# A change to a kernel

A Trainium2 kernel in raw Bass. Each change is traced through the code before it is run; then its result is given, and at the end why.

## The inputs

From the reference program:

~~~python
D_MODEL = 1024
BATCH = 1
SEQ = 1024
DEPTH = 1
HEAD_DIM = 64
SB_HEADS = 8
SB_WIDTH = SB_HEADS * HEAD_DIM
CONV_GROUPS = 4
CONV_WIDTH_CH = CONV_GROUPS * HEAD_DIM
MEM_HEADS = 4
MEM_WIDTH = MEM_HEADS * HEAD_DIM
MIX_WIDTH = SB_WIDTH + CONV_WIDTH_CH + MEM_WIDTH
N_MEM = 256
CONV_K = 3
SB_BLOCK = 128
EPS = 1e-6
SPLIT_POINTS = [
    SB_WIDTH,
    2 * SB_WIDTH,
    3 * SB_WIDTH,
    3 * SB_WIDTH + CONV_WIDTH_CH,
    3 * SB_WIDTH + 2 * CONV_WIDTH_CH,
    3 * SB_WIDTH + 3 * CONV_WIDTH_CH,
    3 * SB_WIDTH + 3 * CONV_WIDTH_CH + MEM_WIDTH,
]
PROJ_WIDTH = 3 * SB_WIDTH + 3 * CONV_WIDTH_CH + MEM_WIDTH + MIX_WIDTH
_first_inputs = first_inputs
_narrow_inputs = first_inputs
GRID_W = 64
CTX_LEN = 256
N_Q_HEADS = 8
N_KV_HEADS = 2
Q_GROUP = N_Q_HEADS // N_KV_HEADS
ATT_Q_W = N_Q_HEADS * HEAD_DIM
ATT_KV_W = N_KV_HEADS * HEAD_DIM
Q_BLOCK = 128
ROPE_THETA = 10000.0
ROPE_AXIS_DIM = HEAD_DIM // 2
HY_W = D_MODEL // 4
HY_ORDER = 2
HY_SHORT = 3
def setup_inputs(seed=0):
    out = dict(first_inputs(seed))
    for name, value in second_inputs(seed + 1).items():
        if name != "x":
            out[name + "_2"] = value
    for name, value in third_inputs(seed + 2).items():
        if name != "x":
            out[name + "_3"] = value
    return out
def setup_inputs(seed=0):
    import zlib
    import numpy as np
    out = dict(_drawn_inputs(seed))
    spreads = {}
    factors = {'ctx_2': 8.0,
     'c_ctx_2': 4.371,
     'norm1_g_2': 7.047,
     'norm2_g_2': 7.163,
     'q_gain_2': 8.0,
     'k_gain_2': 8.0,
     'hy_short_b_2': 8.0,
     'hy_f_b1_2': 7.163,
     'hy_f_b2_2': 6.294,
     'hy_f_freq_2': 8.0}
    for name, (base, spread) in spreads.items():
        noise = np.random.default_rng([zlib.crc32(name.encode()), seed]).standard_normal(out[name].shape)
        drawn = base * np.exp(spread * noise) if base else spread * noise
        out[name] = jnp.asarray(drawn.astype(out[name].dtype))
    for name, factor in factors.items():
        out[name] = (out[name] * factor).astype(out[name].dtype)
    return out
~~~

## The kernel

This version passes the check below. Parts that the changes do not touch are left out, as marked.

~~~python
from contextlib import ExitStack
import numpy as np
import concourse.bass as bass
from concourse import mybir
from concourse.bass import ds
F32 = mybir.dt.float32
I32 = mybir.dt.int32
U32 = mybir.dt.uint32
ALU = mybir.AluOpType
ACT = mybir.ActivationFunctionType
AX = mybir.AxisListType
P = 128
T = 1024
HALF = 512
# ... lines 15 to 32 left out
    def sb(self, name, shape, dt=F32):
        return self.ctx.enter_context(self.nc.sbuf_tensor(f"{self.name}_{name}", shape, dt))
    def ps(self, name, shape):
        return self.ctx.enter_context(self.nc.psum_tensor(f"{self.name}_{name}", shape, F32))
    def sem(self, name):
        self.sems.append(self.nc.alloc_semaphore(f"{self.name}_{name}"))
        return self.sems[-1]
    def block(self):
        return self.ctx.enter_context(self.nc.Block())
# ... lines 42 to 67 left out
        out_sb = [ph.sb(f"out{s}", [P, tokens]) for s in range(2)]
# ... lines 69 to 77 left out
        block = ph.block()
# ... lines 79 to 193 left out
def stream_gemm_phase(nc, name, w_dram, act_dram, out_dram):
    KC, N = act_dram.shape[0] // P, w_dram.shape[1]
    NT = N // P
    RING = 4
# ... lines 198 to 202 left out
        out_sb = [ph.sb(f"out{n}", [P, T]) for n in range(NT)]
        acc = [[ph.ps(f"acc{n}{h}", [P, HALF]) for h in range(2)] for n in range(NT)]
        loaded = [ph.sem(f"loaded{r}") for r in range(RING)]
        hi_ready, w_lo_ready = ph.sem("hi_ready"), ph.sem("w_lo_ready")
        x_lo_ready = [ph.sem(f"x_lo_ready{h}") for h in range(2)]
        summed, copied, stored = ph.sem("summed"), ph.sem("copied"), ph.sem("stored")
        block = ph.block()
# ... lines 210 to 238 left out
        def _(pool):
            for c in range(KC):
                r, s = c % RING, c % 2
                pool.wait_ge(hi_ready, 2 * c + 2)
                nc.gpsimd.tensor_tensor(x_part[s][1][:, HALF:T], x_sb[r][:, HALF:T], x_part[s][0][:, HALF:T].bitcast(F32),
                                        ALU.subtract).then_inc(x_lo_ready[1], 1)
# ... lines 245 to 258 left out
        def _(act):
            act.wait_ge(summed, KC)
            for n in range(NT):
                for h in range(2):
                    nc.scalar.activation(out_sb[n][:, h * HALF:(h + 1) * HALF], acc[n][h][:, :], ACT.Copy).then_inc(copied, 1)
def transpose_phase(nc, name, ident, src_dram, dst, tokens):
    KC = src_dram.shape[1] // P
    NB = KC // 4
# ... lines 267 to 269 left out
        turned = [[ph.ps(f"turned{s}{b}", [P, 4, P]) for b in range(NB)] for s in range(2)]
        rows_loaded = [ph.sem(f"rows_loaded{s}") for s in range(2)]
        turned_ready = [ph.sem(f"turned_ready{s}") for s in range(2)]
        copied = [ph.sem(f"copied{s}") for s in range(2)]
        block = ph.block()
# ... lines 275 to 306 left out
def norm_phase(nc, name, sum_matrix, src, dst, groups, g_vecs, tokens=T, scale_cols=None, shift_cols=None, src_dram=None,
               store_dram=None, eps=EPS, bound=ALU.add):
    chunks = [c for g, _ in groups for c in g]
    KC = len(chunks)
# ... lines 311 to 316 left out
        inv = [ph.sb(f"inv{s}", [P, HALF]) for s in range(2)]
        sums = [ph.ps(f"sums{s}", [P, HALF]) for s in range(2)]
# ... lines 319 to 321 left out
        ln_ready, inv_ready, scaled, shifted = ph.sem("ln_ready"), ph.sem("inv_ready"), ph.sem("scaled"), ph.sem("shifted")
        stored = ph.sem("stored")
        block = ph.block()
# ... lines 325 to 432 left out
def attend_phase(nc, name, ident, n_heads, parts, v_src, out_dram, out_row0, dv, nk, scale, causal_mask=None):
    NQ, NB = T // P, nk // P
# ... lines 435 to 440 left out
    with Phase(nc, name) as ph:
# ... lines 442 to 450 left out
        probs = [ph.sb(f"probs{b}", [P, nk]) for b in range(2)]
        probsT = [ph.sb(f"probsT{b}", [P, NB, P]) for b in range(2)]
        out_sb = [ph.sb(f"out{s}", [P, T]) for s in range(2)]
        top, neg_top = [ph.sb(f"top{b}", [P, 1]) for b in range(2)], [ph.sb(f"neg_top{b}", [P, 1]) for b in range(2)]
        total, inv = [ph.sb(f"total{b}", [P, 1]) for b in range(2)], [ph.sb(f"inv{b}", [P, 1]) for b in range(2)]
        NSB = -(-nk // HALF)
        SB = 2 if 3 * NSB + 2 <= 8 else 1
        scores = [ph.ps(f"scores{b}", [P, NSB * HALF]) for b in range(SB)]
        turned = ph.ps("turned", [P, NSB * 4, P])
        o_ps = [ph.ps(f"o{h}", [P, HALF]) for h in range(2)]
        loaded = [ph.sem(f"loaded{s}") for s in range(2)]
        v_turned, v_ready = ph.sem("v_turned"), ph.sem("v_ready")
        scores_ready, top_ready, neg_ready = ph.sem("scores_ready"), ph.sem("top_ready"), ph.sem("neg_ready")
        probs_ready, inv_ready, divided = ph.sem("probs_ready"), ph.sem("inv_ready"), ph.sem("divided")
        turned_ready, turned_copied, o_ready = ph.sem("turned_ready"), ph.sem("turned_copied"), ph.sem("o_ready")
        o_copied, stored = ph.sem("o_copied"), [ph.sem(f"stored{s}") for s in range(2)]
        zeroed = ph.sem("zeroed")
        v_turns = [0] if v_one else [0, NQ - 1]
        block = ph.block()
# ... lines 470 to 488 left out
        def _(pe):
            if any(narrow):
                pe.wait_ge(zeroed, 2 * sum(narrow))
            with pe.Fori(0, pairs) as pair:
# ... lines 493 to 518 left out
                def turn(j):
# ... lines 520 to 523 left out
                    if j in v_turns:
                        pe.wait_ge(v_ready, pair * len(v_turns) + (v_turns.index(j) + 1))
                    for b in range(blocks(i)):
                        tr = nc.tensor.transpose(turned[:, b, :], probs[j % 2][:, b * P:(b + 1) * P], ident[:, :])
                    tr.then_inc(turned_ready, 1)
                def product(j):
# ... lines 530 to 533 left out
                    for b in range(blocks(i)):
                        mm = nc.tensor.matmul(o_ps[i // 4][0:dv, (i % 4) * P:(i % 4 + 1) * P], v_sb[s][:, b, v0(s):v0(s) + dv],
                                              probsT[j % 2][:, b, :], start=(b == 0), stop=(b == blocks(i) - 1))
                    mm.then_inc(o_ready, 1)
# ... lines 538 to 546 left out
        def _(dve):
            with dve.Fori(0, pairs) as pair:
                def inverse(j):
                    dve.wait_ge(probs_ready, pair * TILES + (j + 1))
                    nc.vector.reciprocal(inv[j % 2][:, :], total[j % 2][:, :]).then_inc(inv_ready, 1)
                def maximum(j):
                    s, i = tiles[j]
                    if i == 0 and (s == 0 or not v_one):
                        dve.wait_ge(v_turned, pair * len(v_turns) + (s + 1))
                        nc.vector.tensor_copy(v_sb[s][:, :, :], turned[:, 0:NB, :]).then_inc(v_ready, 1)
                    dve.wait_ge(scores_ready, pair * TILES + (j + 1))
                    nc.vector.reduce_max(top[j % 2][:, :], scores[j % SB][:, 0:blocks(i) * P], AX.X).then_inc(top_ready, 1)
                    dve.wait_ge(top_ready, pair * TILES + (j + 1))
                    nc.vector.tensor_scalar(neg_top[j % 2][:, :], top[j % 2][:, :], -scale, None, ALU.mult).then_inc(neg_ready, 1)
                def copy(j):
                    s, i = tiles[j]
                    dve.wait_ge(turned_ready, pair * TILES + (j + 1))
                    if j >= 2:
                        dve.wait_ge(o_ready, pair * TILES + (j - 1))
                    nc.vector.tensor_copy(probsT[j % 2][:, 0:blocks(i), :], turned[:, 0:blocks(i), :]).then_inc(turned_copied, 1)
# ... lines 567 to 574 left out
        def _(act):
            for s in range(2):
                act.sem_inc(stored[s], 16)
            with act.Fori(0, pairs) as pair:
                def leave(g):
                    s, h = g // 2, g % 2
                    act.wait_ge(o_ready, pair * TILES + 4 * (g + 1))
                    if h == 0:
                        act.wait_ge(stored[s], pair * 16 + 16)
                    nc.scalar.activation(out_sb[s][0:dv, h * HALF:(h + 1) * HALF], o_ps[h][0:dv, :], ACT.Copy).then_inc(o_copied, 1)
                    if h == 1:
                        act.wait_ge(o_copied, pair * 4 + (g + 1))
                        act.dma_start(out_dram[ds((pair * 2 + s) * dv + out_row0, dv), :], out_sb[s][0:dv, :]).then_inc(stored[s], 16)
                for j in range(TILES + 2):
                    if j < TILES:
                        act.wait_ge(neg_ready, pair * TILES + (j + 1))
                        if j >= 2:
                            act.wait_ge(turned_ready, pair * TILES + (j - 1))
                        n = blocks(tiles[j][1]) * P
                        nc.scalar.activation(probs[j % 2][:, 0:n], scores[j % SB][:, 0:n], ACT.Exp, bias=neg_top[j % 2][:, :],
                                             scale=scale, accum_out=total[j % 2][:, :]).then_inc(probs_ready, 1)
                        act.wait_ge(inv_ready, pair * TILES + (j + 1))
                        nc.scalar.activation(probs[j % 2][:, 0:n], probs[j % 2][:, 0:n], ACT.Copy,
                                             scale=inv[j % 2][:, :]).then_inc(divided, 1)
                    if j >= 5 and (j - 5) % 4 == 0:
                        leave((j - 5) // 4)
            for s in range(2):
                act.wait_ge(stored[s], 16 * pairs + 16)
        @block.gpsimd
        def _(pool):
            for n in range(len(parts)):
                if narrow[n]:
# ... lines 607 to 612 stand in the diff
    steps = [(g, kt) for g, (s, h) in enumerate(groups) for kt in reversed(range(4 * h + 4))]
    NS = len(steps)
    ends = [max(j for j in range(NS) if steps[j][0] == g) for g in range(4)]
    def col0(j):
        g, kt = steps[j]
        return max(0, kt - 4 * groups[g][1]) * P
    def diagonal(j):
        g, kt = steps[j]
        return kt >= 4 * groups[g][1]
    def first(j):
        return j == 0 or steps[j - 1][0] != steps[j][0]
    diagonals = [sum(diagonal(x) for x in range(j + 1)) for j in range(NS)]
    with Phase(nc, name) as ph:
# ... lines 626 to 636 left out
        out_sb = [ph.sb(f"out{s}", [64, T]) for s in range(2)]
        z_ps = [ph.ps(f"z{b}", [P, HALF]) for b in range(4)]
        o_ps = [ph.ps(f"o{b}", [64, HALF]) for b in range(2)]
        v_ps = ph.ps("v_turned", [P, T // P, P])
        zeroed, loaded, scaled = ph.sem("zeroed"), ph.sem("loaded"), ph.sem("scaled")
        v_turned, v_ready = ph.sem("v_was_turned"), ph.sem("v_ready")
        z_ready, abs_ready, exp_ready, log_ready = ph.sem("z_ready"), ph.sem("abs_ready"), ph.sem("exp_ready"), ph.sem("log_ready")
        sp_made, sp_ready, later_ready = ph.sem("sp_made"), ph.sem("sp_ready"), ph.sem("later_ready")
        exponent_ready, weights_ready, o_ready = ph.sem("exponent_ready"), ph.sem("weights_ready"), ph.sem("o_ready")
        triangle_ready, hi_ready, parts_ready = ph.sem("triangle_ready"), ph.sem("hi_ready"), ph.sem("parts_ready")
        o_copied, stored = ph.sem("o_copied"), [ph.sem(f"stored{s}") for s in range(2)]
        block = ph.block()
# ... lines 649 to 661 left out
        def _(pool):
# ... lines 663 to 669 left out
            with pool.Fori(0, pairs) as pair:
                for j in range(NS):
                    c0, old = col0(j), P * diagonal(j)
# ... lines 673 to 676 left out
                    if old or first(j):
# ... lines 678 to 680 left out
                        c0 = end
# ... lines 682 to 685 left out
        def _(pe):
            pe.wait_ge(zeroed, 3)
            pe.wait_ge(triangle_ready, 1)
            with pe.Fori(0, pairs) as pair:
                def score(j):
# ... lines 691 to 809 left out
        block = ph.block()
        @block.sync
        def _(sp):
            for dst, src in pairs:
                sp.dma_start(dst, src).then_inc(loaded, 16)
            sp.wait_ge(loaded, 16 * len(pairs))
# ... lines 816 to 818 left out
        taps, bias = ph.sb("taps", [P, n_chunks, 3]), ph.sb("bias", [P, n_chunks])
        z = [ph.sb(f"z{s}", [P, T + 2]) for s in range(2)]
        before = [ph.sb(f"before{s}", [P, T]) for s in range(2)]
        after = [ph.sb(f"after{s}", [P, T]) for s in range(2)]
# ... lines 823 to 825 left out
        stored, done = [ph.sem(f"stored{s}") for s in range(2)], ph.sem("done")
        block = ph.block()
# ... lines 828 to 881 left out
        def _(act):
            with act.Fori(0, n_pairs) as i:
                for s in range(2):
                    act.wait_ge(used[s], i + 1)
                    act.dma_start(out(i * 2 + s), acc[s][:, :]).then_inc(stored[s], 16)
            for s in range(2):
                act.wait_ge(stored[s], 16 * n_pairs + 16)
# ... lines 889 to 895 left out
        block = ph.block()
        @block.sync
        def _(sp):
            for s in range(SLOTS):
                sp.dma_start(gate[s][:, :], gate_rows(s)).then_inc(loaded[s], 16)
            with sp.Fori(1, n_chunks // SLOTS) as i:
                for s in range(SLOTS):
                    sp.wait_ge(used[s], i)
                    sp.dma_start(gate[s][:, :], gate_rows(i * SLOTS + s)).then_inc(loaded[s], 16)
        @block.scalar
        def _(act):
            with act.Fori(0, n_chunks // SLOTS) as i:
                for s in range(SLOTS):
                    act.wait_ge(loaded[s], i * 16 + 16)
                    nc.scalar.activation(sig[s][:, :], gate[s][:, :], ACT.Sigmoid).then_inc(sig_ready[s], 1)
# ... lines 911 to 928 left out
        moved_ready, parts_ready, out_ready, stored = ph.sem("moved_ready"), ph.sem("parts_ready"), ph.sem("out_ready"), ph.sem("stored")
        block = ph.block()
        @block.tensor
        def _(pe):
            for j, (n, c, h) in enumerate(steps):
                if j >= 2:
                    pe.wait_ge(parts_ready, 2 * (j - 1))
                nc.tensor.matmul(moved[j % 2][:, :], rot[:, :], src[:, c, h * HALF:(h + 1) * HALF], start=True,
                                 stop=True).then_inc(moved_ready, 1)
# ... lines 938 to 949 left out
        def _(sp):
            for n in range(len(chunks)):
                sp.wait_ge(out_ready, 2 * n + 2)
                rows = dst_rows[n]
                sp.dma_start(rows, out[n][0:rows.shape[0], :]).then_inc(stored, 16)
            sp.wait_ge(stored, 16 * len(chunks))
# ... lines 956 to 962 left out
        bias = [ph.sb(f"bias{s}", [2, HALF]) for s in range(2)]
        rows = [ph.sb(f"rows{s}", [2, HALF]) for s in range(2)]
        acc = [ph.ps(f"acc{s}", [2, HALF]) for s in range(2)]
        turned = [ph.ps(f"turned{s}", [P, 4, 2]) for s in range(2)]
        cond_loaded, sig_ready, silu_ready = ph.sem("cond_loaded"), ph.sem("sig_ready"), ph.sem("silu_ready")
        loaded, acc_ready = [ph.sem(f"loaded{s}") for s in range(2)], [ph.sem(f"acc_ready{s}") for s in range(2)]
        rows_ready, turned_ready = [ph.sem(f"rows_ready{s}") for s in range(2)], [ph.sem(f"turned_ready{s}") for s in range(2)]
        cols_ready = [ph.sem(f"cols_ready{s}") for s in range(2)]
        block = ph.block()
# ... lines 972 to 987 left out
        def _(act):
            act.wait_ge(cond_loaded, 32)
            nc.scalar.activation(sig[:, :, :], cond[:, :, :], ACT.Sigmoid).then_inc(sig_ready, 1)
# ... lines 991 to 1024 left out
    for _ in range(2):
# ... lines 1026 to 1037 left out
    for part in two_pi_parts():
# ... lines 1039 to 1044 left out
    NT = T // P
# ... lines 1046 to 1060 left out
        block = ph.block()
# ... lines 1062 to 1143 left out
        scaled, prods, ready, stored = ph.sem("scaled"), ph.sem("prods"), ph.sem("ready"), ph.sem("stored")
        block = ph.block()
# ... lines 1146 to 1180 left out
        loaded, summed, ready, stored = ph.sem("loaded"), ph.sem("summed"), ph.sem("ready"), ph.sem("stored")
        block = ph.block()
        @block.sync
        def _(sp):
            for dst, src in ((y, y_rows), (z, z_rows), (g, g_rows)):
                sp.dma_start(dst[:, :, :], src.rearrange("(c p) t -> p c t", p=P)).then_inc(loaded, 16)
            load_columns(sp, dcol[:, :], d_vec, loaded)
            sp.wait_ge(ready, chunks)
            sp.dma_start(out_rows.rearrange("(c p) t -> p c t", p=P), y[:, :, :]).then_inc(stored, 16)
            sp.wait_ge(stored, 16)
# ... lines 1191 to 1201 left out
    spans, at = [], 0
    for rows in branches:
        spans.append((at, at + rows.shape[0] // P))
        at = spans[-1][1]
# ... lines 1206 to 1217 left out
        block = ph.block()
# ... lines 1219 to 1233 left out
        def _(act):
            with act.Fori(0, n_pairs) as i:
                for s in range(2):
                    act.wait_ge(loaded[s], i * (16 * (NBR + 1)) + 16 * (NBR + 1))
                    nc.scalar.activation(gate[s][:, :, :], gate[s][:, :, :], ACT.Sigmoid).then_inc(gate_ready[s], 1)
# ... lines 1239 to 1273 left out
    NT, E = T // P, N_EXPERTS
    with Phase(nc, name) as ph:
        w_sb = ph.sb("w", [P, KD, E])
        top, total, inv = ph.sb("top", [P, NT]), ph.sb("total", [P, NT]), ph.sb("inv", [P, NT])
        affT, work, mask = ph.sb("affT", [E, T]), ph.sb("work", [E, T]), ph.sb("mask", [E, T])
        ones, count, slot = ph.sb("ones", [E, T]), ph.sb("count", [E, T]), ph.sb("slot", [E, T])
# ... lines 1280 to 1283 left out
        turned = [ph.ps(f"turned{b}", [P, 4, P]) for b in range(2)]
        w_loaded, logits_ready, done = ph.sem("w_loaded"), ph.sem("logits_ready"), ph.sem("done")
        exp_ready, aff_ready, affT_ready = ph.sem("exp_ready"), ph.sem("aff_ready"), ph.sem("affT_ready")
        slot_ready, slotT_ready, stored = ph.sem("slot_ready"), ph.sem("slotT_ready"), [ph.sem(f"stored{b}") for b in range(2)]
# ... lines 1288 to 1295 left out
        turned_ready, turned_copied, x_stored = ph.sem("turned_ready"), ph.sem("turned_copied"), ph.sem("x_stored")
        block = ph.block()
# ... lines 1298 to 1395 left out
    E, NT = N_EXPERTS, T // P
    NF = FF // HALF
    NJ = NF // 2
    CH, RING, HIS = 24, 8, 4
# ... lines 1400 to 1414 left out
        turned, x_turned = ph.ps("turned", [P, 4, P]), ph.ps("x_turned", [P, 4, P])
        y_ps = [ph.ps(f"y_ps{h}", [P, HALF]) for h in range(2)]
        loaded = [ph.sem(f"loaded{r}") for r in range(RING)]
        chunks_used, hi_ready = ph.sem("chunks_used"), ph.sem("hi_ready")
        lo_ready = ph.sem("lo_ready")
# ... lines 1420 to 1424 left out
        turned_ready, act_hi_ready, actT_ready = ph.sem("turned_ready"), ph.sem("act_hi_ready"), ph.sem("actT_ready")
        y_ready = ph.sem("y_ready")
        block = ph.block()
# ... lines 1428 to 1520 left out
            def split(e, n):
                act.wait_ge(loaded[n % RING], e * (16 * PER_SLOT) + 16 * (n // RING + 1))
                act.wait_ge(chunks_used, used(e, n - HIS + 1))
                nc.scalar.activation(w_hi[n % HIS][:, :, :], ring[n % RING], ACT.Copy).then_inc(hi_ready, 1)
# ... lines 1525 to 1571 left out
            def split(e, n):
                dve.wait_ge(hi_ready, e * CH + (n + 1))
                nc.vector.tensor_tensor(w_lo[n % HIS][:, :, :], ring[n % RING], w_hi[n % HIS][:, :, :].bitcast(F32),
                                        ALU.subtract).then_inc(lo_ready, 1)
# ... lines 1576 to 1580 left out
            def product(e, f):
                h = f % 2
                dve.wait_ge(sig_ready, e * NF + (f + 1))
                if f >= 2:
                    dve.wait_ge(turned_ready, e * NF + (f - 1))
                nc.vector.tensor_tensor(act_sb[h][:, :], gate_ps[h][:, :], sig[h][:, :], ALU.mult).then_inc(prod_ready, 1)
# ... lines 1587 to 1653 left out
    NT = T // P
    with Phase(nc, name) as ph:
        rows = [ph.sb(f"rows{s}", [P, D]) for s in range(2)]
        turned = [[ph.ps(f"turned{s}{b}", [P, 4, P]) for b in range(2)] for s in range(2)]
        loaded = [ph.sem(f"loaded{s}") for s in range(2)]
        turned_ready, added = ph.sem("turned_ready"), ph.sem("added")
        block = ph.block()
        @block.sync
        def _(sp):
            for t in range(NT):
                if t >= 2:
                    sp.wait_ge(turned_ready, 2 * (t - 1))
                sp.dma_start(rows[t % 2][:, :], src_dram[t * P:(t + 1) * P, :]).then_inc(loaded[t % 2], 16)
# ... lines 1667 to 1678 left out
        def _(dve):
            for t in range(NT):
                for f in range(KD):
                    dve.wait_ge(turned_ready, 2 * t + f // 4 + 1)
                    out = x[:, f, t * P:(t + 1) * P]
                    nc.vector.scalar_tensor_tensor(out=out, in0=turned[t % 2][f // 4][:, f % 4, :], scalar=gain[:, f:f + 1],
                                                   in1=out, op0=ALU.mult, op1=ALU.add).then_inc(added, 1)
# ... lines 1686 to 1690 left out
        block = ph.block()
        @block.sync
        def _(sp):
            sp.dma_start(pos[:, :], positions.to_broadcast([P, T])).then_inc(loaded, 16)
            sp.dma_start(freq[:, :], freq_col).then_inc(loaded, 16)
# ... lines 1696 to 1707 left out
        def _(act):
            for n, out in enumerate((sin, cos)):
                act.wait_ge(done, 3 + 7 * (n + 1))
                nc.scalar.activation(out[:, :], out[:, :], ACT.Sin).then_inc(ready, 1)
            act.wait_ge(ready, 2)
# ... lines 1713 to 1721 left out
        ready, stored = [ph.sem(f"ready{s}") for s in range(SLOTS)], [ph.sem(f"stored{s}") for s in range(SLOTS)]
        block = ph.block()
# ... lines 1724 to 1730 left out
        def _(sp):
            load_columns(sp, mix[:, :], mu, mix_loaded)
            def load(i, s):
                sp.wait_ge(ready[s], i + 1)
                sp.dma_start(p[s][:, 1:], src(i * SLOTS + s)).then_inc(loaded[s], 16)
            turns(sp, load)
# ... lines 1737 to 1753 left out
        def _(act):
            def store(i, s):
                act.wait_ge(ready[s], i + 2)
                act.dma_start(out(i * SLOTS + s), diff[s][:, :]).then_inc(stored[s], 16)
            turns(act, store)
            for s in range(SLOTS):
                act.wait_ge(stored[s], 16 * (n_turns + 1) + 16 * (s < rest))
# ... lines 1761 to 1768 left out
        bias = [ph.sb(f"bias{n}", [P, RC]) for n in range(2)]
# ... lines 1770 to 1772 left out
        block = ph.block()
        steps = [(n, c, h) for n in range(2) for c in range(RC) for h in range(2)]
        @block.sync
        def _(sp):
            sp.dma_start(x[:, :], x_rows).then_inc(loaded, 16)
            for n, (src, b) in enumerate(((w_in_a, bias_a), (w_in_b, bias_b))):
                sp.dma_start(w[n][64 * n:64 * n + 64, :], src).then_inc(loaded, 16)
                load_columns(sp, bias[n][:, :], b, loaded)
        @block.vector
        def _(dve):
            for n in range(2):
                nc.vector.memset(w[n][64 - 64 * n:128 - 64 * n, :], 0.0).then_inc(zeroed, 1)
        @block.scalar
        def _(act):
            act.wait_ge(loaded, 16 * 5)
            nc.scalar.activation(x[0:64, :], x[0:64, :], ACT.Tanh).then_inc(x_ready, 1)
            for j, (n, c, h) in enumerate(steps):
                act.wait_ge(acc_ready, j + 1)
                nc.scalar.activation((sig_a, sig_b)[n][:, c, h * HALF:(h + 1) * HALF], acc[j % 4][:, :], ACT.Sigmoid,
                                     bias=bias[n][:, c:c + 1]).then_inc(out_ready, 1)
# ... lines 1793 to 1806 left out
        block = ph.block()
        @block.sync
        def _(sp):
            load_columns(sp, col[:, :], vec, loaded)
            for c in range(C):
                sp.dma_start(dst[:, c, :], rows[c]).then_inc(loaded, 16)
        @block.vector
        def _(dve):
            dve.wait_ge(loaded, 16 * (C + 1))
            for c in range(C):
                nc.vector.tensor_scalar(dst[:, c, :], dst[:, c, :], col[:, c:c + 1], None, ALU.mult).then_inc(ready, 1)
# ... lines 1818 to 1826 left out
        sums = [ph.ps(f"sums{h}", [P, HALF]) for h in range(2)]
# ... lines 1828 to 1830 left out
        out_ready, chunk_done, stored = ph.sem("out_ready"), ph.sem("chunk_done"), ph.sem("stored")
        block = ph.block()
# ... lines 1833 to 1905 left out
    same = (i[:, None] // CHUNK) == (i[None, :] // CHUNK)
# ... lines 1907 to 1983 left out
                    def product(out, lhsT, rhs, start=True, stop=True):
                        for q in range(NP):
                            mm = nc.tensor.matmul(out[:, q, :], lhsT[:, q, :], rhs[:, q, :], start=start, stop=stop,
                                                  skip_group_check=True)
                        return mm
# ... lines 1989 to 2103 left out
def center_phase(nc, name, block_ones, rows, dst):
    C = len(rows)
# ... lines 2106 to 2111 left out
        def _(sp):
            for c in range(C):
                sp.dma_start(dst[:, c, :], rows[c]).then_inc(loaded, 16)
        @block.tensor
        def _(pe):
            pe.wait_ge(loaded, 16 * C)
            for j, (c, h) in enumerate(steps):
                if j >= 2:
                    pe.wait_ge(ready, j - 1)
                nc.tensor.matmul(sums[j % 2][:, :], block_ones[:, :], dst[:, c, h * HALF:(h + 1) * HALF], start=True,
                                 stop=True).then_inc(sums_ready, 1)
# ... lines 2123 to 2130 left out
def add_phase(nc, name, dst, other, store_rows=None):
    with Phase(nc, name) as ph:
# ... lines 2133 to 2135 left out
        def _(dve):
            for c in range(dst.shape[1]):
                nc.vector.tensor_tensor(dst[:, c, :], dst[:, c, :], other[:, c, :], ALU.add).then_inc(done, 1)
# ... lines 2139 to 2141 left out
            def _(sp):
                for c, rows in enumerate(store_rows):
                    sp.wait_ge(done, c + 1)
                    sp.dma_start(rows, dst[:, c, :]).then_inc(stored, 16)
                sp.wait_ge(stored, 16 * len(store_rows))
def output_phase(nc, name, ident, x, out_dram):
    groups = 2 * (T // P)
    with Phase(nc, name) as ph:
        turned = [ph.ps(f"turned{b}", [P, 4, P]) for b in range(4)]
        rows = [ph.sb(f"rows{b}", [P, D]) for b in range(2)]
        turned_ready, copied, stored = ph.sem("turned_ready"), ph.sem("copied"), [ph.sem(f"stored{b}") for b in range(2)]
        block = ph.block()
        @block.tensor
        def _(pe):
            for g in range(groups):
# ... lines 2157 to 2159 left out
                for b in range(4):
                    tr = nc.tensor.transpose(turned[g % 4][:, b, :], x[:, f0 + b, t * P:(t + 1) * P], ident[:, :])
                tr.then_inc(turned_ready, 1)
        @block.vector
        def _(dve):
            for g in range(groups):
# ... lines 2166 to 2168 left out
                dve.wait_ge(turned_ready, g + 1)
                nc.vector.tensor_copy(rows[t % 2][:, f0 * P:(f0 + 4) * P].rearrange("p (b n) -> p b n", b=4),
                                      turned[g % 4][:, :, :]).then_inc(copied, 1)
        @block.sync
        def _(sp):
            for t in range(T // P):
                sp.wait_ge(copied, 2 * t + 2)
                sp.dma_start(out_dram[t * P:(t + 1) * P, :], rows[t % 2][:, :]).then_inc(stored[t % 2], 16)
            for b in range(2):
                sp.wait_ge(stored[b], 16 * (T // P // 2))
SB_W, CONV_W, MEM_W = 512, 256, 256
# ... lines 2180 to 2182 left out
QM1 = U1 + 3 * CONV_W
GATE1 = QM1 + MEM_W
W1 = GATE1 + D
N_MEM = 256
# ... lines 2187 to 2191 left out
N_CTX = 256
# ... lines 2193 to 2203 left out
def first_block(nc, A, C, xT):
    ident, ones = C["ident"], C["ones"]
    scratch = lambda n, rows, cols=T: nc.dram_tensor(n, [rows, cols], F32).ap()
    p, y = scratch("proj1", W1), scratch("mixed1", D)
    mem_kv = scratch("mem_kv", 2 * MEM_W, N_MEM)
    with Phase(nc, "b1") as b1:
        hT = b1.sb("hT", [P, KD, T])
        all_chunks = [(list(range(KD)), D)]
        transpose_phase(nc, "b1_turn", ident, A["x"][0], xT, T)
        norm_phase(nc, "b1_norm", ones, xT, hT, all_chunks, pieces(A["g_in"][0]))
        gemm_phase(nc, "b1_in", hT, A["w_in"][0], D, 0, W1, out_dram=p)
        with Phase(nc, "b1m") as m:
            memT = m.sb("memT", [P, KD, N_MEM])
            transpose_phase(nc, "mem_turn", ident, A["mem"][0], memT, N_MEM)
            norm_phase(nc, "mem_norm", ones, memT, memT, all_chunks, pieces(A["g_mem"][0]), tokens=N_MEM)
            gemm_phase(nc, "mem_kv", memT, A["w_mem_kv"][0], D, 0, 2 * MEM_W, tokens=N_MEM, out_dram=mem_kv)
        stick_phase(nc, "stick", ident, C["strict"], C["neg_future"], C["neg_upper"], C["neg_ones"],
                    p[Q1:Q1 + SB_W, :], p[K1:K1 + SB_W, :], p[V1:V1 + SB_W, :], y[0:SB_W, :], SB_W // 64)
# ... lines 2222 to 2230 stand in the diff
        gemm_phase(nc, "b1_out", hT, A["w_out"][0], D, 0, D, residual=xT)
        norm_phase(nc, "b1_final", ones, xT, xT, all_chunks, pieces(A["g_final"]))
def second_block(nc, A, C, xT):
    ident, ones, block_ones = C["ident"], C["ones"], C["block_ones"]
    scratch = lambda n, rows, cols=T: nc.dram_tensor(n, [rows, cols], F32).ap()
    p, pc = scratch("proj2", W2), scratch("proj2_ctx", 256, N_CTX)
    q, kx, vx = scratch("q2", 512), scratch("k2", P, T + N_CTX), scratch("v2", P, T + N_CTX)
    att, hy, fn = scratch("att2", 512), scratch("hy2", 256), scratch("fn2", 256)
    w_in = A["w_in_2"][0]
    all_chunks = [(list(range(KD)), D)]
    with Phase(nc, "b2") as b2:
# ... lines 2242 to 2246 left out
        with Phase(nc, "b2c") as c:
# ... lines 2248 to 2252 left out
            norm_phase(nc, "ctx_k_norm", block_ones, k_sb, k_sb, [([0], 64)], [A["k_gain_2"][0]], tokens=N_CTX,
                       src_dram=[pc[0:P, :]], store_dram=[kx[:, T:T + N_CTX]])
        with Phase(nc, "b2m") as m:
            hT = m.sb("hT", [P, KD, T])
            norm_phase(nc, "b2_norm", ones, xT, hT, all_chunks, norm1, scale_cols=scale1, shift_cols=shift1)
            gemm_phase(nc, "b2_in", hT, w_in, D, 0, W2, out_dram=p)
        with Phase(nc, "b2q") as m:
            qk, rope_cos, rope_sin = m.sb("qk", [P, 5, T]), m.sb("cos", [P, T]), m.sb("sin", [P, T])
            load_phase(nc, "b2_tables", [(rope_cos[:, :], A["grid_cos"]), (rope_sin[:, :], A["grid_sin"]),
                                         (vx[:, 0:T], p[V2:V2 + P, :]), (vx[:, T:T + N_CTX], pc[P:2 * P, :])])
            norm_phase(nc, "qk_norm", block_ones, qk, qk, [([n], 64) for n in range(5)],
# ... lines 2264 to 2272 stand in the diff
            gemm_phase(nc, f"{table}_dft", None, p[FN2:FN2 + 256, :], 256, 0, T, tokens=256, act_dram=A[table],
                       out_dram=over_channels, out_row0=T * n)
        stream_gemm_phase(nc, "token_dft", over_channels, A["token_tables"], fn)
        with Phase(nc, "b2o") as m:
            merged = m.sb("merged", [P, KD, T])
            merge_phase(nc, "merge", [att, hy, fn], A["w_branch_2"][0],
                        lambda b, n: p[ds(n * P + (GATE2 + b * D), P), :], merged)
            gemm_phase(nc, "b2_out", merged, A["w_out_2"][0], D, 0, D, residual=xT, res_gain=gain1)
        with Phase(nc, "b2e") as m:
            h_rows, expert_sums = scratch("h_rows", T, D), scratch("expert_sums", T, D)
# ... lines 2283 to 2294 left out
def hyena(nc, A, C, p, hy):
    ident, ones, W = C["ident"], C["ones"], 256
    scratch = lambda n, rows, cols=T: nc.dram_tensor(n, [rows, cols], F32).ap()
# ... lines 2298 to 2320 left out
def third_block(nc, A, C, xT):
    ident, ones, block_ones = C["ident"], C["ones"], C["block_ones"]
    scratch = lambda n, rows, cols=T: nc.dram_tensor(n, [rows, cols], F32).ap()
# ... lines 2324 to 2330 left out
    with Phase(nc, "b3c") as m:
        ends, bonus = m.sb("ends", [P, 4, T // 64]), m.sb("bonus", [P, 4, T])
        ps = scratch("shifted3", 3 * 512 + P)
# ... lines 2334 to 2351 left out
            def _(sp):
                load_columns(sp, ln_bias[:, :], A["rw_ln_b_3"][0], loaded)
                sp.wait_ge(loaded, 16)
# ... lines 2355 to 2365 left out
def latent_attention(nc, A, C, p, y):
    ident, ones = C["ident"], C["ones"]
    scratch = lambda n, rows, cols=T: nc.dram_tensor(n, [rows, cols], F32).ap()
# ... lines 2369 to 2389 left out
def three_blocks(nc, A, out):
    with Phase(nc, "top") as top:
# ... lines 2392 to 2394 left out
        C = {n: squares[:, j, :] for j, n in enumerate(SQUARE_CONSTANTS)}
# ... lines 2396 to 2452 left out
~~~

## The check

Each version is built for the chip and then run in the instruction-level simulator with its race detector on. The run must end, and the outputs must be finite and agree with the reference within bounds. A version can fail by a data race, a semaphore race, a deadlock, NaN or inf, wrong values, a read of memory that it has not written, or a refusal by the build. The simulator fills memory that was never written with NaN and refuses most reads of bytes that still belong to an earlier tile.

## Change 1, to the kernel above

~~~diff
--- before.py
+++ after.py
@@ -607,6 +607,280 @@
                     for s in range(2):
                         h = 64 * (1 - s)
                         nc.gpsimd.memset(q_sb[s][n][h:h + 64, :], 0.0).then_inc(zeroed, 1)
+def head_attend_phase(nc, name, ident, ones, n_heads, per_kv, q_rows, k_rows, v_rows, out_dram, out_row0, nk, scale):
+    NQ, NB = T // P, nk // P
+    NT, NKV = n_heads * NQ, n_heads // per_kv
+    NV = NKV // 2
+    TURNS = [(b, min(4, NB - b)) for b in range(0, NB, 4)]
+    NG = len(TURNS)
+    PIECES = [(k0, min(HALF, nk - k0)) for k0 in range(0, nk, HALF)]
+    NP = len(PIECES)
+    RING = 5
+    STATS, PROBS = 4, 3
+    kv_step = [8 * per_kv * g - 6 for g in range(NKV)]
+    with Phase(nc, name) as ph:
+        q_raw = [ph.sb(f"q_raw{b}", [P, T]) for b in range(2)]
+        q_two = [ph.sb(f"q_two{b}", [P, T], F32R) for b in range(2)]
+        k_raw = [ph.sb(f"k_raw{g}", [P, nk]) for g in range(NKV)]
+        k_hi = [ph.sb(f"k_hi{g}", [P, nk], F32R) for g in range(NKV)]
+        k_lo = [ph.sb(f"k_lo{g}", [P, nk], F32R) for g in range(NKV)]
+        v_raw = [ph.sb(f"v_raw{c}", [P, nk]) for c in range(NV)]
+        v_two = [ph.sb(f"v_two{g}", [P, NB, P], F32R) for g in range(NKV)]
+        probs = [ph.sb(f"probs{b}", [P, nk]) for b in range(PROBS)]
+        pT_hi = [ph.sb(f"pT_hi{b}", [P, NB, 2 * P], F32R) for b in range(2)]
+        pT_lo = [ph.sb(f"pT_lo{b}", [P, NB, 2 * P], F32R) for b in range(2)]
+        tops, sums = ph.sb("tops", [P, STATS, NP]), ph.sb("sums", [P, STATS, NP])
+        neg_top, total, inv = ph.sb("neg_top", [P, STATS]), ph.sb("total", [P, STATS]), ph.sb("inv", [P, STATS])
+        diag = [ph.sb(f"diag{b}", [P, P]) for b in range(STATS)]
+        o_lo = [ph.sb(f"o_lo{b}", [64, 2 * P]) for b in range(2)]
+        o_sum = [ph.sb(f"o_sum{b}", [64, 2 * P]) for b in range(2)]
+        out_sb = [ph.sb(f"out{b}", [64, T]) for b in range(2)]
+        piece_ps = [ph.ps(f"piece{b}", [P, HALF]) for b in range(RING)]
+        turned = [ph.ps(f"turned{b}", [P, 4, P]) for b in range(2)]
+        o_ps = ph.ps("o", [P, HALF])
+        k_loaded, v_loaded = [ph.sem(f"k_loaded{g}") for g in range(NKV)], [ph.sem(f"v_loaded{c}") for c in range(NV)]
+        q_loaded = [ph.sem(f"q_loaded{b}") for b in range(2)]
+        k_hi_ready, k_ready = ph.sem("k_hi_ready"), ph.sem("k_ready")
+        q_hi_ready, q_ready = ph.sem("q_hi_ready"), ph.sem("q_ready")
+        v_turned, v_hi_ready, v_ready = ph.sem("v_was_turned"), ph.sem("v_hi_ready"), ph.sem("v_ready")
+        piece_ready, piece_max, top_ready, piece_exp = (ph.sem("piece_ready"), ph.sem("piece_max"), ph.sem("top_ready"),
+                                                        ph.sem("piece_exp"))
+        total_ready, inv_ready, diag_ready, inv_spread = (ph.sem("total_ready"), ph.sem("inv_ready"), ph.sem("diag_ready"),
+                                                          ph.sem("inv_spread"))
+        turned_ready, hi_ready, lo_ready = ph.sem("turned_ready"), ph.sem("hi_ready"), ph.sem("lo_ready")
+        o_ready, o_lo_ready, o_sum_ready, o_done = (ph.sem("o_ready"), ph.sem("o_lo_ready"), ph.sem("o_sum_ready"),
+                                                    ph.sem("o_done"))
+        stored = [ph.sem(f"stored{b}") for b in range(2)]
+        block = ph.block()
+        def kv_of(j):
+            return j // NQ // per_kv
+        def turn_ready_count(j):
+            return NG * (j + 1)
+        @block.sync
+        def _(sp):
+            def load_q(hd):
+                for r in range(2):
+                    sp.dma_start(q_raw[hd % 2][64 * r:64 * r + 64, :], q_rows(hd)).then_inc(q_loaded[hd % 2], 16)
+            def load_k(g):
+                for r in range(2):
+                    sp.dma_start(k_raw[g][64 * r:64 * r + 64, :], k_rows(g)).then_inc(k_loaded[g], 16)
+            load_k(0)
+            load_q(0)
+            for c in range(NV):
+                sp.dma_start(v_raw[c][:, :], v_rows(c)).then_inc(v_loaded[c], 16)
+            load_q(1)
+            for g in range(1, NKV):
+                load_k(g)
+            for hd in range(n_heads):
+                if hd + 2 < n_heads:
+                    sp.wait_ge(q_ready, hd + 1)
+                    load_q(hd + 2)
+                sp.wait_ge(o_done, NQ // 2 * (hd + 1))
+                sp.dma_start(out_dram[hd * 64 + out_row0:hd * 64 + out_row0 + 64, :], out_sb[hd % 2][:, :]).then_inc(stored[hd % 2], 16)
+            for b in range(2):
+                sp.wait_ge(stored[b], 16 * (n_heads // 2))
+        @block.gpsimd
+        def _(pool):
+            def split_q(hd):
+                b = hd % 2
+                pool.wait_ge(q_loaded[b], 32 * (hd // 2 + 1))
+                if hd >= 2:
+                    pool.wait_ge(piece_ready, NP * NQ * (hd - 1))
+                nc.gpsimd.tensor_copy(q_two[b][:, :], q_raw[b][:, :]).then_inc(q_hi_ready, 1)
+                pool.wait_ge(q_hi_ready, hd + 1)
+                nc.gpsimd.tensor_tensor(q_two[b][64:P, :], q_raw[b][64:P, :], q_two[b][64:P, :].bitcast(F32),
+                                        ALU.subtract).then_inc(q_ready, 1)
+                pool.wait_ge(q_ready, hd + 1)
+            split_q(0)
+            split_q(1)
+            for j in range(NT):
+                pool.wait_ge(inv_ready, j + 1)
+                if j >= STATS:
+                    pool.wait_ge(inv_spread, j // 2 - 1)
+                nc.gpsimd.tensor_scalar(diag[j % STATS][:, :], ident[:, :], inv[:, j % STATS:j % STATS + 1], None,
+                                        ALU.mult).then_inc(diag_ready, 1)
+                if j % NQ == 2 and j // NQ >= 1 and j // NQ + 1 < n_heads:
+                    pool.wait_ge(diag_ready, j + 1)
+                    split_q(j // NQ + 1)
+        @block.tensor
+        def _(pe):
+            def score(j):
+                hd, i, g = j // NQ, j % NQ, kv_of(j)
+                if i == 0:
+                    pe.wait_ge(q_ready, hd + 1)
+                    pe.wait_ge(k_ready, g + 1)
+                for n, (k0, kn) in enumerate(PIECES):
+                    x = j * NP + n
+                    if x >= RING:
+                        pe.wait_ge(piece_exp, x - RING + 1)
+                    q = q_two[hd % 2][:, i * P:(i + 1) * P]
+                    nc.tensor.matmul(piece_ps[x % RING][:, 0:kn], q, k_hi[g][:, k0:k0 + kn], start=True, stop=False)
+                    nc.tensor.matmul(piece_ps[x % RING][:, 0:kn], q, k_lo[g][:, k0:k0 + kn], start=False,
+                                     stop=True).then_inc(piece_ready, 1)
+            def turn(j, g):
+                b0, bn = TURNS[g]
+                x = j * NG + g
+                if g == 0:
+                    pe.wait_ge(piece_exp, NP * (j + 1))
+                if x >= 2:
+                    pe.wait_ge(lo_ready, x - 1)
+                for b in range(bn):
+                    tr = nc.tensor.transpose(turned[x % 2][:, b, :], probs[j % PROBS][:, (b0 + b) * P:(b0 + b + 1) * P], ident[:, :])
+                tr.then_inc(turned_ready, 1)
+            def product(m, half):
+                g = kv_of(2 * m)
+                if half == 0:
+                    if m >= 1:
+                        pe.wait_ge(o_done, m)
+                    for t in range(2):
+                        j = 2 * m + t
+                        pe.wait_ge(diag_ready, j + 1)
+                        mm = nc.tensor.matmul(o_ps[0:64, 2 * P + t * P:2 * P + (t + 1) * P], ones[:, 0:64], diag[j % STATS][:, :],
+                                              start=True, stop=True)
+                    mm.then_inc(inv_spread, 1)
+                    pe.wait_ge(lo_ready, NG * (2 * m + 2))
+                for b in range(half * NB // 2, (half + 1) * NB // 2):
+                    for part in (pT_hi, pT_lo):
+                        mm = nc.tensor.matmul(o_ps[:, 0:2 * P], v_two[g][:, b, :], part[m % 2][:, b, :],
+                                              start=(b == 0 and part is pT_hi), stop=(b == NB - 1 and part is pT_lo))
+                if half == 1:
+                    mm.then_inc(o_ready, 1)
+            for c in range(NV):
+                pe.wait_ge(v_loaded[c], 16)
+                for n, (b0, bn) in enumerate(TURNS):
+                    for b in range(bn):
+                        tr = nc.tensor.transpose(piece_ps[(NG * c + n) % RING][:, b * P:(b + 1) * P],
+                                                 v_raw[c][:, (b0 + b) * P:(b0 + b + 1) * P], ident[:, :])
+                    tr.then_inc(v_turned, 1)
+            pe.wait_ge(v_ready, 2 * NG * NV)
+            score(0)
+            score(1)
+            for j in range(NT + 2):
+                if j < NT:
+                    turn(j, 0)
+                    if NG > 1:
+                        turn(j, 1)
+                if j + 2 < NT:
+                    score(j + 2)
+                if j >= 2 and j % 2 == 0:
+                    product(j // 2 - 1, 0)
+                if j >= 2 and j % 2 == 1:
+                    product(j // 2 - 1, 1)
+                if j < NT and NG > 2:
+                    turn(j, 2)
+        @block.scalar
+        def _(act):
+            def split_k(g):
+                act.wait_ge(k_loaded[g], 32)
+                nc.scalar.activation(k_hi[g][:, :], k_raw[g][:, :], ACT.Copy, scale=scale).then_inc(k_hi_ready, 1)
+            def split_v(c):
+                for n, (b0, bn) in enumerate(TURNS):
+                    x = c * NG + n
+                    act.wait_ge(v_turned, x + 1)
+                    for r in range(2):
+                        src = piece_ps[x % RING][:, 0:bn * P].rearrange("p (b n) -> p b n", n=P)[:, :, 64 * r:64 * r + 64]
+                        nc.scalar.activation(v_two[2 * c + r][:, b0:b0 + bn, 0:64], src, ACT.Copy).then_inc(v_hi_ready, 1)
+            def exponent(j):
+                act.wait_ge(top_ready, j + 1)
+                if j >= PROBS:
+                    act.wait_ge(turned_ready, turn_ready_count(j - PROBS))
+                s = j % STATS
+                for n, (k0, kn) in enumerate(PIECES):
+                    nc.scalar.activation(probs[j % PROBS][:, k0:k0 + kn], piece_ps[(j * NP + n) % RING][:, 0:kn], ACT.Exp,
+                                         bias=neg_top[:, s:s + 1], accum_out=sums[:, s, n:n + 1]).then_inc(piece_exp, 1)
+            def split(j, g):
+                b0, bn = TURNS[g]
+                x, m, t0 = j * NG + g, j // 2, j % 2 * P
+                act.wait_ge(turned_ready, x + 1)
+                if m >= 2 and j % 2 == 0 and g == 0:
+                    act.wait_ge(o_ready, m - 1)
+                nc.scalar.activation(pT_hi[m % 2][:, b0:b0 + bn, t0:t0 + P], turned[x % 2][:, 0:bn, :], ACT.Copy).then_inc(hi_ready, 1)
+            def lower_half(m):
+                act.wait_ge(o_ready, m + 1)
+                nc.scalar.activation(o_lo[m % 2][:, :], o_ps[64:P, 0:2 * P], ACT.Copy).then_inc(o_lo_ready, 1)
+            split_k(0)
+            for c in range(NV):
+                split_v(c)
+            exponent(0)
+            for j in range(NT + 3):
+                for g in range(1, NKV):
+                    if j == kv_step[g]:
+                        split_k(g)
+                if j >= 4 and j % 2 == 0:
+                    lower_half(j // 2 - 2)
+                if j < NT:
+                    for g in range(min(2, NG)):
+                        split(j, g)
+                if j + 1 < NT:
+                    exponent(j + 1)
+                if j < NT and NG > 2:
+                    split(j, 2)
+        @block.vector
+        def _(dve):
+            def split_k(g):
+                dve.wait_ge(k_hi_ready, g + 1)
+                nc.vector.scalar_tensor_tensor(out=k_lo[g][:, :], in0=k_raw[g][:, :], scalar=scale, in1=k_hi[g][:, :].bitcast(F32),
+                                               op0=ALU.mult, op1=ALU.subtract).then_inc(k_ready, 1)
+            def split_v(c):
+                for n, (b0, bn) in enumerate(TURNS):
+                    x = c * NG + n
+                    dve.wait_ge(v_hi_ready, 2 * x + 2)
+                    for r in range(2):
+                        src = piece_ps[x % RING][:, 0:bn * P].rearrange("p (b n) -> p b n", n=P)[:, :, 64 * r:64 * r + 64]
+                        v2 = v_two[2 * c + r]
+                        nc.vector.tensor_tensor(v2[:, b0:b0 + bn, 64:P], src, v2[:, b0:b0 + bn, 0:64].bitcast(F32),
+                                                ALU.subtract).then_inc(v_ready, 1)
+            def maximum(j):
+                s = j % STATS
+                for n, (k0, kn) in enumerate(PIECES):
+                    x = j * NP + n
+                    dve.wait_ge(piece_ready, x + 1)
+                    nc.vector.reduce_max(tops[:, s, n:n + 1], piece_ps[x % RING][:, 0:kn], AX.X).then_inc(piece_max, 1)
+                dve.wait_ge(piece_max, NP * (j + 1))
+                nc.vector.reduce_max(neg_top[:, s:s + 1], tops[:, s, :], AX.X, negate=True).then_inc(top_ready, 1)
+            def inverse(j):
+                s = j % STATS
+                dve.wait_ge(piece_exp, NP * (j + 1))
+                nc.vector.reduce_sum(total[:, s:s + 1], sums[:, s, :], AX.X).then_inc(total_ready, 1)
+                dve.wait_ge(total_ready, j + 1)
+                if j >= STATS:
+                    dve.wait_ge(diag_ready, j - STATS + 1)
+                nc.vector.reciprocal(inv[:, s:s + 1], total[:, s:s + 1]).then_inc(inv_ready, 1)
+            def split(j, g):
+                b0, bn = TURNS[g]
+                x, m, t0 = j * NG + g, j // 2, j % 2 * P
+                dve.wait_ge(hi_ready, x + 1)
+                nc.vector.tensor_tensor(pT_lo[m % 2][:, b0:b0 + bn, t0:t0 + P], turned[x % 2][:, 0:bn, :],
+                                        pT_hi[m % 2][:, b0:b0 + bn, t0:t0 + P].bitcast(F32), ALU.subtract).then_inc(lo_ready, 1)
+            def leave(m):
+                hd = 2 * m // NQ
+                dve.wait_ge(o_lo_ready, m + 1)
+                nc.vector.tensor_tensor(o_sum[m % 2][:, :], o_ps[0:64, 0:2 * P], o_lo[m % 2][:, :], ALU.add).then_inc(o_sum_ready, 1)
+                dve.wait_ge(o_sum_ready, m + 1)
+                if hd >= 2:
+                    dve.wait_ge(stored[hd % 2], 16 * (hd // 2))
+                c0 = 2 * m % NQ * P
+                nc.vector.tensor_tensor(out_sb[hd % 2][:, c0:c0 + 2 * P], o_ps[0:64, 2 * P:4 * P], o_sum[m % 2][:, :],
+                                        ALU.mult).then_inc(o_done, 1)
+            split_k(0)
+            for c in range(NV):
+                split_v(c)
+            maximum(0)
+            maximum(1)
+            for j in range(NT + 3):
+                for g in range(1, NKV):
+                    if j == kv_step[g]:
+                        split_k(g)
+                if j >= 4 and j % 2 == 0:
+                    leave(j // 2 - 2)
+                if j < NT:
+                    inverse(j)
+                    for g in range(min(2, NG)):
+                        split(j, g)
+                if j + 2 < NT:
+                    maximum(j + 2)
+                if j < NT and NG > 2:
+                    split(j, 2)
 def stick_phase(nc, name, ident, strict, neg_future, neg_upper, neg_ones, qT, kT, vT, out_dram, n_heads):
     pairs = n_heads // 2
     groups = [(s, h) for s in range(2) for h in range(2)]
@@ -2222,9 +2496,9 @@
         at = lambda row0: (lambda c: p[ds(c * P + row0, P), :])
         short_conv_phase(nc, "conv", 1, at(U1), at(C1), at(B1), A["conv_w"][0], A["conv_b"][0], 2,
                          lambda c: y[ds(c * P + SB_W, P), :])
-        head = lambda a, row0: (lambda q, s: a[ds((q * 2 + s) * 64 + row0, 64), :])
-        attend_phase(nc, "mem", ident, MEM_W // 64, [(64, head(p, QM1), head(mem_kv, 0))], head(mem_kv, MEM_W),
-                     y, SB_W + CONV_W, 64, N_MEM, 64 ** -0.5)
+        head_attend_phase(nc, "mem", ident, ones, MEM_W // 64, 1, lambda h: p[QM1 + h * 64:QM1 + h * 64 + 64, :],
+                          lambda g: mem_kv[g * 64:g * 64 + 64, :], lambda c: mem_kv[MEM_W + c * P:MEM_W + (c + 1) * P, :],
+                          y, SB_W + CONV_W, N_MEM, 64 ** -0.5)
         norm_phase(nc, "b1_out_norm", ones, hT, hT, [([0, 1, 2, 3], SB_W), ([4, 5], CONV_W), ([6, 7], MEM_W)],
                    pieces(A["g_sb_out"][0]) + pieces(A["g_conv_out"][0]) + pieces(A["g_mem_out"][0]), src_dram=rows_of(y))
         gate_phase(nc, "b1_gate", hT, at(GATE1))
@@ -2264,9 +2538,8 @@
                        [A["q_gain_2"][0]] * 4 + [A["k_gain_2"][0]], src_dram=rows_of(p, Q2, 5))
             rope_phase(nc, "qk_rope", C["pair_rot"], qk, range(5), rope_cos, rope_sin,
                        rows_of(q) + [kx[:, 0:T]])
-        attend_phase(nc, "gqa", ident, 8, [(64, lambda r, s: q[ds((r * 2 + s) * 64, 64), :],
-                                            lambda r, s: kx[ds((r // 2) * 64, 64), :])],
-                     lambda r, s: vx[ds((r // 2) * 64, 64), :], att, 0, 64, T + N_CTX, 64 ** -0.5)
+        head_attend_phase(nc, "gqa", ident, ones, 8, 4, lambda h: q[h * 64:h * 64 + 64, :], lambda g: kx[g * 64:g * 64 + 64, :],
+                          lambda c: vx[:, :], att, 0, T + N_CTX, 64 ** -0.5)
         hyena(nc, A, C, p, hy)
         over_channels = scratch("over_channels", 2 * T, 256)
         for n, table in enumerate(("channel_cos", "channel_sin")):
~~~

### Trace

1. The hunks in order.
- Hunk 1 adds `head_attend_phase`: eight PSUM tensors (`piece_ps` x5, `turned` x2, `o_ps`), F32R halves of q, k, v and the probabilities, rings `STATS`=4, `PROBS`=3, `RING`=5, and about thirty semaphores.
- Hunk 2 replaces "mem": 4 heads, `per_kv` 1, nk 256. So NB=2, NT=32, NKV=4, NV=2, NG=1, NP=1, `kv_step`=[-6,2,10,18].
- Hunk 3 replaces "gqa": 8 heads, `per_kv` 4, nk 1280. So NB=10, NT=64, NKV=2, NV=1, NG=3, NP=3, `kv_step`=[-6,26].

2. Space. PSUM uses 5+2+1 = 8 tensors of 2 KiB, exactly eight banks. SBUF for gqa per partition in KiB: q 16, k 30, `v_raw` 5, `v_two` 10, `probs` 15, `pT` 40, `diag` 2, `o_lo`/`o_sum` 4, out 8, about 130. `xT` adds 32. The residents are not all printed, but a large margin to 208 remains.

3. Arithmetic. `q_two` holds rounded q in rows 0-63 and the remainder in 64-127; `k_hi` and `k_lo` repeat k in both halves. The K=128 product therefore sums q_hi and q_lo against each k part. `scale` enters k_hi through `ACT.Copy, scale=scale` and k_lo through `op0=ALU.mult`, once each. `bias=neg_top` is minus the maximum, and `Exp` has no second scale. `ones[:, 0:64]` against `diag` spreads 1/total over 64 rows. `v_two` has v_hi in columns 0-63 and v_lo in 64-127, so the halves of `o_ps` add to the result.

4. Source rows. K of "mem" is `mem_kv[g*64...]` and V is `mem_kv[256+c*128...]`; `v_two[2*c+r]` takes channels 64r, head 2c+r. For gqa, `kv_of(j)=j//8//4` gives 0 for tiles 0-31 and 1 for 32-63, matching the old `r // 2` over head pairs. Output rows are `hd*64+out_row0`, as before. The producers of `kx`, `vx` and `mem_kv` are earlier phases.

5. Does a `start` in `o_ps` destroy a partial sum? The Trainium skill's PSUM page says `first_mm` clears bits of the whole bank on the written quadrants and leaves data. The two spread matmuls (columns 256-511) come first and are closed; then b=0 hi starts columns 0-255. Between half 0 and half 1 the PE writes only `turned` and `piece_ps`. The next spread waits `o_done` m. The accumulated sum and spread data both survive.

6. Who else touches that bank? ACT reads `o_ps[64:P]` after `o_ready`; DVE reads after `o_lo_ready`; PE returns after `o_done`. The readers take turns. Each DVE instruction has one PSUM input, the other being `o_lo` or `o_sum`.

7. `piece_ps`. V turning uses banks 0-1 (mem) or 0-2 (gqa); `pe.wait_ge(v_ready, 2*NG*NV)` expects 4 or 6, and DVE emits two per group, 4 or 6. In gqa, x=5 in score(1) waits `piece_exp` 1. ACT's exponent(0) needs only `top_ready` 1, from pieces 0-2. DVE reads each tile before `top_ready`, ACT afterwards, and x waits x-4 exponentials. No overlap between engines there.

8. gqa first trips, as a deadlock search. PE j=0: turns 0,1 need `piece_exp` 3; score(2), x=8, needs `piece_exp` 4, from exponent(1). ACT reaches it after split(0,0), split(0,1), which need `turned_ready` 2, already issued. turn(0,2) needs `lo_ready` 1. DVE then does maximum(2) after pieces 6-8 and split(0,2). ACT's split(0,2) waits `turned_ready` 3. The round advances.

9. Trip 3: score(5) needs `piece_exp` 13, given by exponent(4) in ACT trip 3; product(0,1) follows and raises `o_ready` 1. ACT trip 4 opens with lower_half(0), waiting only that. DVE leave(0) raises `o_done` 1, which PE product(1,0) of trip 4 needs after score(6); score(6) needs `piece_exp` 16 from exponent(5), whose `top_ready` 6 came in DVE trip 3. PE turn(4,1), x=13, needs `lo_ready` 12, exactly the end of DVE trip 3. No cycle.

10. Tail. PE j=64 and 65 give product(31,0) and (31,1); ACT and DVE run to j=66 for lower_half(31) and leave(31). `o_done` reaches 32 = 4*8. For mem, product(15,·) falls at 32, 33 and leave(15) at 34; `o_done` 16.

11. Slot reuse. `probs[j%3]` waits for all turns of j-3. `pT_hi[m%2]` waits `o_ready` m-1, and `pT_lo` follows through `hi_ready`. `neg_top[j%4]`, written in trip j-2, follows inverse(j-4), which waited ACT's `piece_exp`. `sums` of j is written after `top_ready` j+1, later on DVE than the waited reduce_sum(j-4). `o_lo[m%2]` is guarded through `o_ready` m+1, whose product waited `o_done` m.

12. Is `diag` overwritten early? At j=4 Pool waits `inv_spread` 1, tiles 0-1; at j=7, 2, tiles 2-3. Both cover tile j-4. `inv` waits `diag_ready` j-3, so that side is exact as well.

13. q pipeline. split_q(2) runs at Pool j=10 after `piece_ready` NP*8, head 0 fully scored. score(16) waits `q_ready` 3 on PE trip 14. load_q(2) waits `q_ready` 1 and `q_loaded[0]` reaches 64. load_q(4) stands behind `o_done` 8, raised in DVE trip 18, while Pool needs it at j=26. split_q(7), the last in gqa, comes at j=50. Pool waits between copy and subtraction on `q_hi_ready`.

14. k_hi/k_lo for g=1: trip 26 (gqa) against score(32) in trip 30; mem trips 2, 10, 18 against 6, 14, 22. Each g has its own buffers, so nothing is overwritten.

15. DMA semaphores. `k_loaded[g]` is awaited only at its full 32, `q_loaded` at multiples of 32 with the next load behind `q_ready`. `stored[b]` reaches 16*(hd//2+1) before DVE writes head hd+2, so two stores never share a wait. The final wait is 16*(n_heads//2).

16. Operands. GpSimd touches SBUF only. Its [64:P] subtraction starts all operands at 64. F32R meets F32R in scores and products; `ones` with `diag` is taken as F32, though the constant's allocation is left out. Support for `negate=True` and the rounding of GpSimd `tensor_copy` into F32R are not settled by the Trainium skill. If the copy did not round, no printed line shows whether the build would object.

17. Names. The removed `head` lambda has no later printed use. `F32R` is not in the printed header; its definition would be in left-out lines. `ones` is local in both blocks.

18. Weighing: no fault was found. The riskiest new access is the reuse of the single `o_ps` bank by three engines, closed by `pe.wait_ge(o_done, m)` behind `o_lo_ready`. Residual risk lies in builder rules for F32R and `negate`. The forecast is a pass.

Verdict before the run: it passes the check (chance of passing: 83 in 100).

### Result

The version passed the check. It also gave the right result on a Trainium2 chip.

## Why change 1 passed

A near version failed with a data race:

~~~text
RaceCondition: Serialization hazard (Pool instruction with Q7 core 0 reading SBUF partitions 64-79 then Pool instruction with Q7 core 4 reading SBUF partitions 64-79): the earlier instruction is Pool instruction #162 and engine Pool is only synchronized with Pool instructions through #161 when the current instruction issues; two Q7 cores both reading, or both writing, the same 16 SBUF partitions at the same time can corrupt data and hang the Pool engine (seen on trn2 hardware). Make the Pool engine wait for the earlier instruction's completion before it issues the current one.
Earlier instruction:
[cut]
~~~

From that version to this one:

~~~diff
--- before.py
+++ after.py
@@ -691,4 +691,5 @@
                 nc.gpsimd.tensor_tensor(q_two[b][64:P, :], q_raw[b][64:P, :], q_two[b][64:P, :].bitcast(F32),
                                         ALU.subtract).then_inc(q_ready, 1)
+                pool.wait_ge(q_ready, hd + 1)
             split_q(0)
             split_q(1)
@@ -700,4 +701,5 @@
                                         ALU.mult).then_inc(diag_ready, 1)
                 if j % NQ == 2 and j // NQ >= 1 and j // NQ + 1 < n_heads:
+                    pool.wait_ge(diag_ready, j + 1)
                     split_q(j // NQ + 1)
         @block.tensor
~~~

The weak spot is the GpSimd queue in `split_q`. The settled fact decides it: Q7 cores are counted from the operand's start partition. The subtraction on `q_two[b][64:P, :]` and `q_raw[b][64:P, :]` starts at 64, so core 0 reads partitions 64-79. A full-height instruction starts at 0, so core 4 reads 64-79. The Trainium skill's GPSIMD page adds that consecutive Pool instructions are no barrier between cores.

`pool.wait_ge(q_hi_ready, hd + 1)` orders the copy before the subtraction. The opposite direction, subtraction before the next full-height instruction, is held by the added `pool.wait_ge(q_ready, hd + 1)`. Without it, `split_q(1)` opens by waiting for `q_loaded[1]`, which is raised by a DMA and says nothing about the subtraction of `split_q(0)`.

The near version's message fits: core 0 reading 64-79 comes first, then core 4 reading 64-79, with Pool synchronized only through #161 when the earlier one is #162. Only the subtraction starts at 64 in the printed Pool code of this phase. The pair is likely the subtraction of `split_q(0)` and the `tensor_copy` of `split_q(1)`; the later instruction is cut from the message. The rule about two cores on the same 16 partitions comes from the message. The other added line, `pool.wait_ge(diag_ready, j + 1)`, stands between two full-height instructions, whose core mapping is the same, so it is not what removes the reported pair.

The trace in hindsight. The forecast was right, but its reasons leave out the place that could break. Step 13 states "Pool waits between copy and subtraction on `q_hi_ready`" and never examines the wait after the subtraction. Step 16 notes "all operands at 64" without drawing the core mapping from it. Step 18 ranks the single `o_ps` bank as the riskiest access; the near run shows a risk in `split_q` that no step closes.

The recounts agree: 130 KiB for the printed gqa buffers, `piece_exp` 13 and 16, `lo_ready` 12, `o_done` 8 in trip 18, and `split_q(7)` at j=50. No numbered statement proves false. The pass settles the doubts about `negate=True`, the F32R copy and the definition of `F32R`. Steps 2, 16 and 17 rested partly on left-out lines.

To carry over. Where GpSimd instructions on a partition slice starting at 64 alternate with full-height ones, map the Q7 cores from each start partition and check for a completion wait in both directions, including across calls of the helper.
